# A change to a kernel

A Trainium2 kernel in raw Bass. Each change is traced through the code before it is run; then its result is given, and at the end why.

## The inputs

From the reference program:

~~~python
D_MODEL = 1024
BATCH = 1
SEQ = 512
DEPTH = 2
GRID_W = 64
CTX_LEN = 256
HEAD_DIM = 64
ROPE_THETA = 10000.0
Q_BLOCK = 128
EPS = 1e-6
GLA_HEADS = 4
GLA_DK = 32
GLA_DV = 64
GLA_WIDTH = GLA_HEADS * GLA_DV
GLA_GATE_RANK = 16
GLA_GATE_NORM = 16.0
GLA_CHUNK = 64
MLA_HEADS = 6
MLA_NOPE = 64
MLA_ROPE = 32
MLA_V = 64
MLA_Q_LORA = 256
MLA_KV_LORA = 256
MLA_WIDTH = MLA_HEADS * MLA_V
GQA_HEADS = 6
GQA_KV_HEADS = 2
GQA_GROUP = GQA_HEADS // GQA_KV_HEADS
GQA_WIDTH = GQA_HEADS * HEAD_DIM
D_MIX = GLA_WIDTH + MLA_WIDTH + GQA_WIDTH
GLA_COLS = (GLA_HEADS * GLA_DK, GLA_HEADS * GLA_DK, GLA_WIDTH, GLA_WIDTH, 2 * GLA_GATE_RANK)
MLA_COLS = (MLA_Q_LORA, MLA_KV_LORA, MLA_ROPE, MLA_WIDTH)
GQA_COLS = (GQA_HEADS * HEAD_DIM, GQA_KV_HEADS * HEAD_DIM, GQA_KV_HEADS * HEAD_DIM, GQA_WIDTH)
IN_COLS = GLA_COLS + MLA_COLS + GQA_COLS
D_IN = sum(IN_COLS)
kernel_name = 'hybrid_gla_mla_gqa_diffusion_trunk'
_drawn_inputs = setup_inputs
def setup_inputs(seed: int = 0) -> dict:
    key = jax.random.key(seed)
    ks = jax.random.split(key, 24)
    f32 = jnp.float32
    L = DEPTH
    def nrm(k, shape, s):
        return jax.random.normal(k, shape, f32) * s
    def gain(k, shape):
        return 1.0 + 0.02 * jax.random.normal(k, shape, f32)
    return {
        'x': nrm(ks[0], (BATCH, SEQ, D_MODEL), 1.0),
        'c': nrm(ks[1], (BATCH, D_MODEL), 1.0),
        'ctx': nrm(ks[2], (BATCH, CTX_LEN, D_MODEL), 1.0),
        'c_ctx': nrm(ks[3], (D_MODEL,), 1.0),
        'norm_w': gain(ks[4], (L, D_MODEL)),
        'w_mod': nrm(ks[5], (L, D_MODEL, 3 * D_MODEL), D_MODEL ** -0.5),
        'b_mod': nrm(ks[6], (L, 3 * D_MODEL), 0.01),
        'w_in': nrm(ks[7], (L, D_MODEL, D_IN), D_MODEL ** -0.5),
        'gla_w_a_fwd': nrm(ks[8], (L, GLA_GATE_RANK, GLA_HEADS * GLA_DK), GLA_GATE_RANK ** -0.5),
        'gla_b_a_fwd': nrm(ks[9], (L, GLA_HEADS * GLA_DK), 0.1),
        'gla_w_a_bwd': nrm(ks[10], (L, GLA_GATE_RANK, GLA_HEADS * GLA_DK), GLA_GATE_RANK ** -0.5),
        'gla_b_a_bwd': nrm(ks[11], (L, GLA_HEADS * GLA_DK), 0.1),
        'gla_norm_w': gain(ks[12], (L, GLA_DV)),
        'mla_q_norm_w': gain(ks[13], (L, MLA_Q_LORA)),
        'mla_w_uq': nrm(ks[14], (L, MLA_Q_LORA, MLA_HEADS * (MLA_NOPE + MLA_ROPE)), MLA_Q_LORA ** -0.5),
        'mla_kv_norm_w': gain(ks[15], (L, MLA_KV_LORA)),
        'mla_w_ukv': nrm(ks[16], (L, MLA_KV_LORA, MLA_HEADS * (MLA_NOPE + MLA_V)), MLA_KV_LORA ** -0.5),
        'gqa_q_norm_w': gain(ks[17], (L, HEAD_DIM)),
        'gqa_k_norm_w': gain(ks[18], (L, HEAD_DIM)),
        'w_out': nrm(ks[19], (L, D_MIX, D_MODEL), D_MIX ** -0.5),
        'final_norm_w': gain(ks[20], (D_MODEL,)),
    }
def setup_inputs(seed=0):
    import zlib
    import numpy as np
    out = dict(_drawn_inputs(seed))
    spreads = {}
    factors = {'norm_w': 4.242,
     'b_mod': 3.903,
     'gla_b_a_fwd': 3.726,
     'gla_b_a_bwd': 4.498,
     'gla_norm_w': 8.0,
     'mla_q_norm_w': 8.0,
     'mla_kv_norm_w': 8.0,
     'gqa_q_norm_w': 8.0,
     'gqa_k_norm_w': 8.0,
     'final_norm_w': 2.947}
    for name, (base, spread) in spreads.items():
        noise = np.random.default_rng([zlib.crc32(name.encode()), seed]).standard_normal(out[name].shape)
        drawn = base * np.exp(spread * noise) if base else spread * noise
        out[name] = jnp.asarray(drawn.astype(out[name].dtype))
    for name, factor in factors.items():
        out[name] = (out[name] * factor).astype(out[name].dtype)
    return out
~~~

## The kernel

This version passes the check below. Parts that the changes do not touch are left out, as marked.

~~~python
from contextlib import ExitStack
import numpy as np
import concourse.bass as bass
from concourse import mybir
ALU = mybir.AluOpType
ACT = mybir.ActivationFunctionType
F32 = mybir.dt.float32
F32R = mybir.dt.float32r
BF16 = mybir.dt.bfloat16
I32 = mybir.dt.int32
AX = mybir.AxisListType.X
P = 128
DEPTH = 2
D = 1024
KD = D // P
NC_TOK, NL_TOK = 256, 512
T = NC_TOK + NL_TOK
TILES = T // P
CTX, LAT = (0, NC_TOK), (NC_TOK, NL_TOK)
# ... lines 20 to 22 left out
MLA_H, NOPE, ROPE, LORA = 6, 64, 32, 256
# ... lines 24 to 84 left out
class Tally:
    def __init__(self, before=None):
        self.before = before
# ... lines 88 to 90 left out
    def sem(self, stage):
        if stage not in self.sems:
            self.sems[stage] = self.ctx.enter_context(self.nc.semaphore(stage))
            self.count[stage] = 0
        return self.sems[stage]
    def up(self, stage, *step, by=1):
        s = self.sem(stage)
        self.count[stage] += by
        self.mark[(stage, step)] = self.count[stage]
        return s, by
    def dma(self, stage, *step):
        return self.up(stage, *step, by=16)
    def at(self, stage, *step):
        return self.sem(stage), self.before.mark[(stage, step)] if self.before else 1
    def let_go(self, group, stage, *step):
        self.freed.setdefault(group, []).append((stage, step))
    def bank(self, group):
        return self.before.order.index(group) % RING if self.before else 0
def build(nc, tally, a, out):
    up, dma, at, let_go = tally.up, tally.dma, tally.at, tally.let_go
    with ExitStack() as ctx:
        tally.ctx, tally.nc = ctx, nc
        def sb(name, shape, dt=F32):
            return ctx.enter_context(nc.sbuf_tensor(name, shape, dt))
        def twice(name, shape):
            with nc.sbuf_tensor(name + "_parts", shape, F32R) as parts:
                pass
            return sb(name, shape), parts
        banks = [ctx.enter_context(nc.psum_tensor(f"bank{i}", [P, 512], F32)) for i in range(RING)]
        pv_banks = [ctx.enter_context(nc.psum_tensor(f"pv{i}", [P, 512], F32)) for i in range(2)]
        def ps(*group):
            return banks[tally.bank(group)]
# ... lines 123 to 129 stand in the diff
              for o in (3072, 2048)]
        qbd = [hA[:, 4096 + 512 * d:4608 + 512 * d].rearrange("p (h t) -> p h t", h=4) for d in range(2)]
        Sbd = [hA[:, 5120 + 512 * d:5632 + 512 * d].rearrange("p (c h v) -> p c h v", c=2, h=4)
               for d in range(2)]
        W, w_lo = twice("W", [P, 2, KD, 512])
        XA = sb("XA", [P, TILES * D])
        X = XA[:].rearrange("p (t n) -> p t n", t=TILES)
        Ef = [XA[:, d * T:(d + 1) * T] for d in range(2)]
        ki = [XA[:, (2 + d) * T:(3 + d) * T] for d in range(2)]
        qd = [XA[:, (4 + d) * T:(5 + d) * T] for d in range(2)]
        kd = [XA[:, (6 + d) * T:(7 + d) * T] for d in range(2)]
# ... lines 141 to 143 left out
        YA, y_lo = twice("YA", [P, KD * T])
        xn = YA[:].rearrange("p (t n) -> p t n", t=TILES)
        Y = YA[:].rearrange("p (k t) -> p k t", k=KD)
        glaqk, glaqk_parts = twice("glaqk", [P, 2, T])
        small = sb("small", [P, T])
        cqkv = sb("cqkv", [P, 4, T])
        CQ = cqkv[:].rearrange("p f t -> p (f t)")
        gate = CQ[:, 0:2048].rearrange("p (s n) -> p s n", s=2)
        fnw = CQ[:, 2048:3072]
        gqk, gqk_parts = twice("gqk", [P, 4, T])
        glav, glav_parts = twice("glav", [P, TILES, 256])
# ... lines 155 to 160 stand in the diff
        tz = sb("tz", [P, 2, 512])
        rt = sb("rt", [P, 2, 512])
        cumA = sb("cumA", [P, 2 * T])
        cum = [cumA[:, d * T:(d + 1) * T] for d in range(2)]
        brow = cumA[:, 0:1024].rearrange("p (b n) -> p b n", b=2)
        modrow = cumA[:, 1024:1536]
        w_units = W[:].rearrange("p a k n -> p (a k n)").rearrange("p (b s k n) -> p b s k n", b=2, s=4, k=KD)
# ... lines 168 to 174 stand in the diff
        sel = con[:, C_SEL:C_SEL + 256].rearrange("p (s n) -> p s n", s=2)
        mask = [con[:, c:c + P].bitcast(I32) for c in (C_MF, C_MB)]
        headed = con[:, C_BD:C_BD + GLA_H]
        cosg, sing, tabm = (con[:, c:c + 512] for c in (C_COSG, C_SING, C_TABM))
        ones = sb("ones", [P, P])
        keep = sb("keep", [P, T], BF16)
        eps = sb("eps", [P, 1])
        vec = rt[0:V_ROWS, 0, 0:P]
        vt = sb("vt", [P, V_ROWS])
        vth = sb("vth", [P, V_ROWS])
        ct = sb("ct", [P, 2, 16])
        sc = sb("sc", [P, KD, 32])
        modc = sb("modc", [P, 16, 2])
        mA = sb("mA", [P, KD, 2])
        mB = sb("mB", [P, KD, 2])
        ssx = sb("ssx", [P, TILES])
        rx = sb("rx", [P, TILES])
        dec = sb("dec", [P, 2, NCHUNK])
        on = sq[:, 0, :].rearrange("p (b c) -> p b c", b=2)
        sqo = sq[:, 1, 0:256]
        ss4 = sb("ss4", [P, 2, 4])
# ... lines 196 to 201 stand in the diff
        y_hi, y_lo = (e[:].rearrange("p (k t) -> p k t", k=KD) for e in (y_hi, y_lo))
        h_hi = y_hi
        h_lo = [h_low[:, k, :] for k in range(5)] + [rounded[:, k, :] for k in range(2)] + [y_lo[:, KD - 1, :]]
# ... lines 205 to 209 left out
        heads = list(range(MLA_H + GQA_H))
        def qbs(l):
            return ([(0, 256, 256)] if l < DEPTH - 1 else []) + [(256, 512, T)]
# ... lines 213 to 217 left out
        def lat_of(l):
            return slice(NC_TOK, T) if l == DEPTH - 1 else slice(0, T)
# ... lines 220 to 225 left out
        def prob_reader(l, slot):
            per = sum(nk // P for _, _, nk in qbs(l))
# ... lines 228 to 235 left out
        def _(sp):
            def block_dma(i):
# ... lines 238 to 240 left out
                if i in AFTER_IN:
                    sp.wait_ge(*at("filled", "F", AFTER_IN[i], "z7", LAT))
# ... lines 243 to 245 left out
                sp.dma_start(dst, src[:, :, 512 * b:512 * b + 512]).then_inc(*dma(stage, i))
            def unit_dma(l, u):
# ... lines 248 to 254 left out
                for o, c, n in cols:
                    sp.dma_start(w_units[:, 0, slot, :, o:o + n], src[:, :, c:c + n])\
                        .then_inc(*dma(f"w_unit{slot}", l, u))
            def rows(r, n, src):
                sp.dma_start(vec[r:r + n, :], src).then_inc(*dma("vec_in"))
# ... lines 260 to 268 left out
            for r, name in ((V_GN, "gla_norm_w"), (V_QN, "gqa_q_norm_w"), (V_KN, "gqa_k_norm_w")):
                for half in range(2):
                    sp.dma_start(vec[r:r + 2, half * 64:half * 64 + 64], a[name]).then_inc(*dma("vec_in"))
            sp.dma_start(con[:, C_ID:C_ID + P], a["consts"][:, C_ID:C_ID + P]).then_inc(*dma("ident_in"))
            for t in range(TILES):
                src = a["ctx"][0, t * P:(t + 1) * P, :] if t < 2 else a["x"][0, (t - 2) * P:(t - 1) * P, :]
                sp.dma_start(X[:, t, :], src).then_inc(*dma("x_in", 0))
            for i in range(1, 4):
                block_dma(i)
            sp.dma_start(con[:, P:C_END], a["consts"][:, P:C_END]).then_inc(*dma("con_in"))
# ... lines 279 to 284 left out
        def _(pool):
# ... lines 286 to 289 left out
            pool.memset(vg[:, :, :, 64:128], 1.0).then_inc(*up("pool_init"))
            pool.memset(wa[:], 0.0).then_inc(*up("pool_init", "wa"))
            pool.wait_ge(*at("pool_init", "keep1"))
# ... lines 293 to 304 stand in the diff
                    pool.wait_ge(*at("filled", "ga", l - 1, 1, LAT))
                    pool.wait_ge(*at("filled", "sc", l - 1, heads[-1], 256, TILES - 1))
                pool.dma_start(wa[0:RANK, 0, :], a["gla_w_a_fwd"][l]).then_inc(*dma("wa_in", l))
                pool.dma_start(wa[RANK:2 * RANK, 1, :], a["gla_w_a_bwd"][l]).then_inc(*dma("wa_in", l))
# ... lines 309 to 316 stand in the diff
                for h in range(2):
                    w = w_units[:, 0, 0].rearrange("p k (g b s j) -> p k g b s j", g=4, b=2, s=2)
                    pool.tensor_copy(w[:, :, 3, :, 1 - h, :], w[:, :, 2, :, h, :]).then_inc(*up("swap_kr", l))
                pool.wait_ge(*at("wu_in", l))
# ... lines 321 to 323 left out
                pool.wait_ge(*at("filled", "F", l, "z7", LAT))
                pool.memset(hA[:, 2048:4096], 0.0).then_inc(*up("bd_zero", l))
                def head_ones(b):
                    pool.wait_ge(*at("bd_zero", l))
                    pool.memset(kh[b][96:97, :], 1.0).then_inc(*up("kh_ones", l, b))
                    pool.wait_ge(*at("kr_rope", l))
                    pool.wait_ge(*at("kh_ones", l, b))
                    pool.tensor_copy(kh[b][64:96, :], small[64:96, :]).then_inc(*up("kh_rope", l, b))
                head_ones(0)
                round_k(l, 0)
# ... lines 334 to 341 left out
                            .then_inc(*up("Sbd", l, t, d))
                pool.wait_ge(*at("filled", "o", l, TILES - 1))
                pool.wait_ge(*at("round_k", l, 0))
# ... lines 345 to 354 stand in the diff
                    for s in range(2):
                        pool.dma_start(brow[s:s + 1, b, :], a["b_mod"][l:l + 1, 2048 + 512 * b:2560 + 512 * b])\
# ... lines 357 to 363 stand in the diff
                        pool.wait_ge(*at("k_pad", l, 0, 1))
                    pool.memset(k_low[g][64:96, :].bitcast(F32), 0.0).then_inc(*up("k_pad", l, g, 0))
                    pool.memset(k_low[g][96:97, :].bitcast(F32), 1.0).then_inc(*up("k_pad", l, g, 1))
                pool.wait_ge(*at("k_pad", l, 1, 1))
                for b in range(2):
                    pool.wait_ge(*at("filled", "sc", l, MLA_H + b - 2, 256, TILES - 1))
# ... lines 370 to 377 left out
                pool.wait_ge(*at("pv_filled", l, MLA_H - 1, 256))
                if l == 0:
                    for t in range(TILES):
                        src = a["ctx"][0, t * P:(t + 1) * P, :] if t < 2 else a["x"][0, (t - 2) * P:(t - 1) * P, :]
                        pool.dma_start(X[:, t, :], src).then_inc(*dma("x_back", l))
                else:
                    pool.wait_ge(*at("x_saved", l - 1))
                    for t in range(2, TILES):
                        pool.dma_start(X[:, t, :], x_dram[(t - 2) * P:(t - 1) * P, :]).then_inc(*dma("x_back", l))
                if l == DEPTH - 1:
                    pool.dma_start(fnw, a["final_norm_w"].partition_broadcast(P)).then_inc(*dma("fnw_in"))
                if l < DEPTH - 1:
                    layer_weights(l + 1)
                    for t in range(2, TILES):
                        pool.wait_ge(*at("resid", l, t, 1))
                        pool.dma_start(x_dram[(t - 2) * P:(t - 1) * P, :], X[:, t, :]).then_inc(*dma("x_saved", l))
            for t in range(2, TILES):
                pool.wait_ge(*at("final", t))
                pool.dma_start(out[0, (t - 2) * P:(t - 1) * P, :], X[:, t, :]).then_inc(*dma("stored"))
            pool.wait_ge(*at("stored"))
        @block.scalar
        def _(act):
# ... lines 400 to 402 left out
            def mod_rows(l, b):
                if b < 4:
# ... lines 405 to 407 left out
                    act.activation(modrow, ps("mod", l, b)[:], ACT.Copy).then_inc(*up("modrow", l, b))
                    let_go(("mod", l, b), "modrow", l, b)
                else:
                    for s in range(2):
                        act.wait_ge(*at("filled", "gate", l, b - 4, s))
                        act.activation(gate[:, s, 512 * (b - 4):512 * (b - 3)], ps("gate", l, b - 4, s)[:],
                                       ACT.Copy).then_inc(*up("gate_row", l, b - 4, s))
# ... lines 415 to 440 left out
            for l in range(DEPTH):
# ... lines 442 to 448 left out
                def unit_high(u):
# ... lines 450 to 455 left out
                    act.activation(w_unit_parts[:, 1, slot], w_units[:, 0, slot], ACT.Copy).then_inc(*up("w_high", l, u))
# ... lines 457 to 469 left out
                for item in SEQ:
# ... lines 471 to 492 left out
                    elif item == "ga":
                        for d in range(2):
# ... lines 495 to 499 left out
                            act.wait_ge(*at("g_abs", l, d, LAT))
# ... lines 501 to 537 left out
                    elif item == "kdT":
                        for d in range(2):
                            for half in range(2):
                                act.wait_ge(*at("filled", "kdT", l, d, half))
                                act.wait_ge(*at("gla_factors", l, d))
                                act.activation(kdtok[d][:, 3 * half:3 * half + 3, :],
                                               ps("kdT", l, d, half)[:, 0:384].rearrange("p (t c) -> p t c", t=3),
                                               ACT.Copy).then_inc(*up("kdtok", l, d, half))
                                let_go(("kdT", l, d, half), "kdtok", l, d, half)
                act.preload_act_table_set("natural_log_exp_and_others")
                def o_out(t):
# ... lines 549 to 551 left out
                    act.activation(on[:, t % 2, :], ps("o", l, t)[:, 0:256], ACT.Copy).then_inc(*up("o_copy", l, t))
                    let_go(("o", l, t), "o_copy", l, t)
# ... lines 554 to 559 left out
                def head_in(h):
# ... lines 561 to 563 left out
                    for c in chunks_of("q", l):
                        act.wait_ge(*at("filled", "qp", l, h, c))
                        r = 64 if c == LAT else 96
                        act.activation(qh[b][0:r, c[0]:sum(c)], ps("qp", l, h, c)[0:r, 0:c[1]], ACT.Copy)\
# ... lines 568 to 584 stand in the diff
                        act.activation(k_twice[r][0:64, :], gqk[64 * r:64 * r + 64, 3, :], ACT.Copy)\
                            .then_inc(*up("k_once", l, r))
                    if part == 0:
                        act.wait_ge(*at("gqa_rope", l, 3))
                        act.wait_ge(*at("filled", "sc", l, h - 2, 256, TILES - 1))
                        if g % 2 == 0:
                            if g:
                                act.wait_ge(*at("q_low", l, h - 1))
                            act.activation(rounded[:, 0, lat], gqk[:, g // 2, lat], ACT.Copy)\
                                .then_inc(*up("q_rounded", l, g // 2))
                        act.activation(q_high[b][0:64, lat], src, ACT.Copy).then_inc(*up("q_high", l, h))
                    if part == 2:
                        act.activation(q_both[b][0:64, lat], src, ACT.Copy).then_inc(*up("q_both", l, h))
                def round_q(h):
                    if h >= 1:
                        act.wait_ge(*at("filled", "mx", l, h - 1, 256, TILES - 1, 1))
                    act.wait_ge(*at("q_in", l, h, LAT))
                    act.wait_ge(*at("q_rope", l, h))
                    act.activation(qr[:, lat_of(l)], qh[h % 2][0:96, lat_of(l)], ACT.Copy)\
                        .then_inc(*up("round_q", l, h))
                def recip(h, q0, nq):
# ... lines 606 to 610 left out
                    act.activation(rd[r:r + 64, 0:nq], pv[s:s + 64, 0:nq], ACT.Ln).then_inc(*up("den_ln", l, h, q0))
                    act.wait_ge(*at("den_ln", l, h, q0))
                    act.activation(rd[r:r + 64, 0:nq], rd[r:r + 64, 0:nq], ACT.Exp, scale=-1.0)\
                        .then_inc(*up("recip", l, h, q0))
                    recips.append((l, h, q0))
                def w_high(n, ks):
                    i = W_POS[("out", l, n)]
                    for k in ks:
# ... lines 619 to 628 left out
                        act.activation(w_hi[n][k], W[:, i % 2, k, :], ACT.Copy).then_inc(*up("w_hi", l, n, k))
                def y_high(ks):
                    for k in ks:
                        act.activation(y_hi[:, k, lat_of(l)], Y[:, k, lat_of(l)], ACT.Copy)\
                            .then_inc(*up("y_hi", l, k))
                def neg_max(h):
# ... lines 635 to 641 stand in the diff
                round_q(0)
                for t in out_tiles(l):
                    o_out(t)
# ... lines 645 to 647 left out
                for h in heads:
                    todo = [(q0, nq, kt) for q0, nq, nk in qbs(l) for kt in range(nk // P)]
                    more = h + 1 < len(heads)
                    if more:
                        if h == 0:
                            act.wait_ge(*at("filled", "o", l, TILES - 1))
                        if h + 1 < MLA_H:
# ... lines 655 to 657 left out
                    for j, (q0, nq, kt) in enumerate(todo):
# ... lines 659 to 661 left out
                        act.activation(prob[slot % 4][:, 0:nq], ps("sc", l, h, q0, kt)[:, 0:nq], ACT.Exp,
                                       scale=MLA_SCALE if h < MLA_H else GQA_SCALE)\
                            .then_inc(*up("prob", l, slot))
                        let_go(("sc", l, h, q0, kt), "prob", l, slot)
# ... lines 666 to 668 left out
                        if j == 0 and h + 1 < MLA_H:
                            round_q(h + 1)
                        if j < 2 and more and h + 1 >= MLA_H:
                            gqa_in(h + 1, j + 1)
                        m = mod_of_head(l, h)
                        if m and m[2] < 4 and j == MAX_FROM[l] - 2:
# ... lines 675 to 681 stand in the diff
                            act.wait_ge(*at("y_attn", l, MLA_H - 1, 256))
                            act.wait_ge(*at("y_gla", l, TILES - 1))
                            y_high((0, 1))
# ... lines 685 to 699 left out
        def _(dve):
            dve.wait_ge(*at("filled", "vec"))
            dve.tensor_copy(vt[:], ps("vec")[:, 0:V_ROWS]).then_inc(*up("vec_turned"))
            let_go(("vec",), "vec_turned")
# ... lines 704 to 738 left out
                        dve.wait_ge(*at("filled", "out", l - 1, out_tiles(l - 1)[-1], 1))
# ... lines 740 to 750 left out
            for l in range(DEPTH):
# ... lines 752 to 767 left out
                for item in SEQ:
                    for u in units_split_at(item):
                        unit_low(u)
                    if item == "small":
                        dve.wait_ge(*at("act_proj", l, "small", LAT))
# ... lines 773 to 798 left out
                    elif item[:3] == "tok":
                        for t in [int(item[3])]:
                            dve.wait_ge(*at("glav", l, t))
                            src = ps("tok", l, t)[:, 256:384].rearrange("p (g v) -> p g v", g=2)
                            for half in range(2):
                                dve.tensor_copy(vg[:, t, :, 128 * half:128 * half + 64], src)\
                                    .then_inc(*up("vg", l, t, half))
                            let_go(("tok", l, t), "vg", l, t, 1)
                    elif item == "ga":
                        for d in range(2):
# ... lines 809 to 816 left out
                            dve.wait_ge(*at("g_min", l, d, LAT))
# ... lines 818 to 832 left out
                    elif item == "glamul":
                        dve.wait_ge(*at("act_proj", l, "glaq", LAT))
                        dve.wait_ge(*at("act_proj", l, "glak", LAT))
                        for d in range(2):
# ... lines 837 to 840 left out
                            dve.tensor_copy(dec[:, d, :], Ef[d][:, e:T:CHUNK]).then_inc(*up("gla_dec", l, d))
# ... lines 842 to 863 left out
                    elif item[:4] == "rope":
# ... lines 865 to 871 left out
                        dve.wait_ge(*at("gqa_norm", l, i, LAT))
# ... lines 873 to 890 left out
                def a_in(t, d):
                    dve.wait_ge(*at("filled", "F", l, "z7", LAT))
# ... lines 893 to 929 left out
                def mla_v():
                    dve.wait_ge(*at("vm_ones", l))
                    for t in range(TILES):
                        dve.wait_ge(*at("filled", "vp", l, t))
                        src = ps("vp", l, t)[:, 0:384].rearrange("p (r e v) -> p r e v", r=3, e=2)
# ... lines 935 to 937 left out
                        let_go(("vp", l, t), "vm", l, t, 1)
                def q_rope(h):
                    p = ps("qp", l, h, LAT)
                    dve.wait_ge(*at("q_in", l, h, LAT))
# ... lines 942 to 949 left out
                    let_go(("qp", l, h, LAT), "q_mul", l, h, 1)
# ... lines 951 to 953 left out
                    dve.tensor_tensor(qh[h % 2][64:96, 256:T], rt[64:96, 0, :], rt[64:96, 1, :], ALU.add)\
                        .then_inc(*up("q_rope", l, h))
                def low_parts(h):
                    g, lat = h - MLA_H, lat_of(l)
                    row = 64 * (g % 2)
# ... lines 959 to 965 stand in the diff
                                          rounded[64 * r:64 * r + 64, 1, :].bitcast(F32), ALU.subtract)\
                            .then_inc(*up("k_low", l, r))
# ... lines 968 to 972 left out
                def maxima(h):
                    if h >= 2:
                        dve.wait_ge(*at("filled", "nm", l, h - 2, 256))
                    elif l:
                        dve.wait_ge(*at("filled", "nm", l - 1, 10 + h, 256))
                    for q0, nq, nk in qbs(l):
                        for t in range(q0 // P, (q0 + nq) // P):
                            if q0 == 0:
                                dve.wait_ge(*at("filled", "mx", l, h, q0, t, 0))
                                dve.tensor_reduce(nmx[:, h % 2, t:t + 1], ps("mx", l, h, q0, t, 0)[:, 0:256], AX,
                                                  ALU.max, negate=True).then_inc(*up("part_max", l, h, q0, t, 0))
                                let_go(("mx", l, h, q0, t, 0), "part_max", l, h, q0, t, 0)
                                continue
                            for half in range(2):
                                dve.wait_ge(*at("filled", "mx", l, h, q0, t, half))
                                if h and t == 2 and not half:
                                    dve.wait_ge(*at("neg_max", l, h - 1))
                                dve.tensor_reduce(mxp[:, t, half:half + 1], ps("mx", l, h, q0, t, half)[:, 0:384],
                                                  AX, ALU.max).then_inc(*up("part_max", l, h, q0, t, half))
                                let_go(("mx", l, h, q0, t, half), "part_max", l, h, q0, t, half)
                    dve.wait_ge(*at("part_max", l, h, 256, TILES - 1, 1))
                    dve.tensor_reduce(nmx[:, h % 2, 2:TILES], mxp[:, 2:TILES, :], AX, ALU.max, negate=True)\
                        .then_inc(*up("neg_max", l, h))
                last_y = [None]
                def normalise(h, q0, nq):
# ... lines 998 to 1009 left out
                    dve.tensor_tensor(y, un[r:r + 64, 0:nq], y, ALU.mult).then_inc(*up("y_attn", l, h, q0))
# ... lines 1011 to 1087 left out
        def _(pe):
# ... lines 1089 to 1095 left out
            def close(mm, *group):
                mm.then_inc(*up("filled", *group))
# ... lines 1098 to 1107 left out
            def mod(l, b):
# ... lines 1109 to 1111 left out
                for r in range(2):
                    for j in range(4):
                        k = 4 * r + j
                        mm = pe.matmul(p[32 * j:32 * j + 32, :], sc[:, k, :], W[:, i % 2, k, :], start=(r == 0),
# ... lines 1116 to 1118 left out
            def mod_turn(l, b):
                if b < 4:
                    q = open_("modT", l, b)
                    pe.wait_ge(*at("modrow", l, b))
                    for f in range(4):
                        mm = pe.transpose(q[:, P * f:P * f + P], modrow[:, P * f:P * f + P], ident)
# ... lines 1125 to 1134 left out
            for l in range(DEPTH):
                for k in range(KD):
                    for part, tiles in ((0, (0, 1)), (1, (2, 3, 4, 5))):
                        p = open_("xT", l, k, part)
                        for j, t in enumerate(tiles):
                            pe.wait_ge(*at("xhat", l, t))
                            mm = pe.transpose(p[:, P * j:P * j + P], xn[:, t, P * k:P * k + P], ident)
                        close(mm, "xT", l, k, part)
                for item in SEQ:
                    if item[:3] == "tok":
                        for t in [int(item[3])]:
# ... lines 1146 to 1151 left out
                            for k in range(KD):
                                pe.matmul(o, h_hi[:, k, tok], high[:, :, k, :], start=(k == 0), stop=False)
                                pe.matmul(o, h_hi[:, k, tok], low[:, :, k, :], start=False, stop=False)
                                mm = pe.matmul(o, h_lo[k][:, tok], high[:, :, k, :], start=False, stop=(k == KD - 1))
                            close(mm, "tok", l, t)
                    elif item in UNIT_OF:
# ... lines 1158 to 1160 left out
                        for c in chunks_of(item, l):
                            p = open_("F", l, item, c)
                            for k in range(KD):
# ... lines 1164 to 1167 left out
                                mm = pe.matmul(p[:, 0:c[1]], high[:, k, :], h_lo[k][:, toks], start=False,
                                               stop=(k == KD - 1))
                            close(mm, "F", l, item, c)
                    elif item == "ga":
                        pe.wait_ge(*at("wa_in", l))
                        pe.wait_ge(*at("act_proj", l, "small", LAT))
# ... lines 1174 to 1178 left out
                    elif item[:2] == "ss":
                        j = int(item[2])
                        for c in norm_chunk(item, "q" if j == 0 else "kv", l):
                            p = open_("ss", l, j, c)
                            pe.wait_ge(*at("lora_sq", l, j, c))
                            for f in range(2):
                                mm = pe.matmul(p[:, 0:c[1]], ones[:], sq[:, f, 0:c[1]], start=(f == 0), stop=(f == 1))
                            close(mm, "ss", l, j, c)
                    elif item[:3] == "gss":
                        i = int(item[3])
                        for c in norm_chunk(item, ("gq0", "gq1", "gq2", "gk")[i], l):
                            p = open_("gss", l, i, c)
                            pe.wait_ge(*at("gqa_sq", l, i, c))
                            half = gss_order(l).index((i, c)) % 2
                            close(pe.matmul(p[:, 0:c[1]], blk, sq[:, half, 0:c[1]], start=True, stop=True),
                                  "gss", l, i, c)
                    elif item[:4] == "rope":
                        i = int(item[4])
                        p = open_("rope", l, i)
                        pe.wait_ge(*at("gqa_norm", l, i, LAT))
                        close(pe.matmul(p[:], perm, gqk[:, i, 256:T], start=True, stop=True), "rope", l, i)
                    elif item == "kdT":
                        for d in range(2):
                            pe.wait_ge(*at("gla_kd", l, d))
                            for half in range(2):
                                p = open_("kdT", l, d, half)
                                for j in range(3):
                                    t = 3 * half + j
                                    mm = pe.transpose(p[:, P * j:P * j + P], kd[d][:, t * P:t * P + P], ident)
                                close(mm, "kdT", l, d, half)
                    elif item[:2] == "ds":
                        pe.wait_ge(*at("glav", l, TILES - 1))
                        for d in [int(item[2])]:
                            pe.wait_ge(*at("kdtok", l, d, 1))
                            for par in range(2):
                                p = open_("ds", l, d, par)
                                r = slice(64 * par, 64 * par + 64)
                                for j in range(TILES):
                                    for h in range(GLA_H):
                                        mm = pe.matmul(p[32 * h:32 * h + 32, 64 * j:64 * j + 64],
# ... lines 1219 to 1228 left out
                def gla_o(t):
# ... lines 1230 to 1236 left out
                    for d in range(2):
                        pe.wait_ge(*at("A_masked", l, t, d))
                        for h in range(GLA_H):
                            mm = pe.matmul(p[:, 64 * h:64 * h + 64], Ab[t % 2][d][:, h, :], glav[:, t, 64 * h:64 * h + 64],
                                           start=False, stop=(d == 1), skip_group_check=True)
                    close(mm, "o", l, t)
                def gla_t(t):
                    p = open_("oT", l, t)
                    pe.wait_ge(*at("o_norm", l, t))
                    for f in range(2):
                        mm = pe.transpose(p[:, P * f:P * f + P], on[:, t % 2, P * f:P * f + P], ident)
                    close(mm, "oT", l, t)
                def project_q(h):
                    if h >= MLA_H:
                        return
                    if h == 0:
                        pe.wait_ge(*at("swap_q", l))
                        pe.wait_ge(*at("lora_norm", l, 1, LAT))
                    for c in chunks_of("q", l):
                        p = open_("qp", l, h, c)
                        for f in range(2):
                            mm = pe.matmul(p[:, 0:c[1]], wuq[:, f, h, :], cqkv[:, f, c[0]:sum(c)], start=(f == 0),
# ... lines 1259 to 1270 stand in the diff
                    return [(h, q0, t, half, min(nk, 384)) for q0, nq, nk in qbs(l)
                            for t in range(q0 // P, (q0 + nq) // P) for half in range(-(-nk // 384))]
                def maxes(groups):
                    for h, q0, t, half, n in groups:
                        if h < MLA_H:
                            pe.wait_ge(*at("round_q", l, h))
                            pe.wait_ge(*at("round_k", l, h))
                            q, k = qr, kr
                        else:
                            pe.wait_ge(*at("q_high", l, h))
                            pe.wait_ge(*at("k_once", l, (h - MLA_H) // 3))
                            pe.wait_ge(*at("k_twice", l, (h - MLA_H) // 3))
                            pe.wait_ge(*at("q_pad", l, h % 2))
                            q, k = q_high[h % 2][0:96, :], k_twice[(h - MLA_H) // 3][0:96, :]
                        p = open_("mx", l, h, q0, t, half)
                        close(pe.matmul(p[:, 0:n], q[:, t * P:t * P + P], k[:, n * half:n * half + n],
                                        start=True, stop=True), "mx", l, h, q0, t, half)
                def max_rows(h):
                    pe.wait_ge(*at("neg_max", l, h))
                    for q0, nq, nk in qbs(l):
# ... lines 1291 to 1305 stand in the diff
                pend = []
                def pv(h, q0, nq, kt, nkt, sl):
                    i = pv_index(l, h, q0)
# ... lines 1309 to 1313 left out
                    if h < MLA_H:
                        v = vm[:, kt, h // 2, 64 * e:64 * e + P]
                    else:
                        v = vg[:, kt, (h - MLA_H) // 3, 64 * e:64 * e + P]
# ... lines 1318 to 1320 left out
                    mm = pe.matmul(pv_banks[i % 2][:, 0:nq], v, prob[sl % 4][:, 0:nq], start=(kt == 0),
                                   stop=(kt == nkt - 1))
                    if kt == nkt - 1:
                        mm.then_inc(*up("pv_filled", l, h, q0))
                    else:
                        mm.then_inc(*up("prob_used", l, sl))
# ... lines 1327 to 1343 left out
                for h in heads:
# ... lines 1345 to 1352 left out
                        project_k(h + 1)
                    flush(0)
                    units = [(q0, nq, kt, nk // P) for q0, nq, nk in qbs(l) for kt in range(nk // P)]
# ... lines 1356 to 1362 stand in the diff
                                pe.wait_ge(*at("k_low", l, (h - MLA_H) // 3))
                                pe.wait_ge(*at("k_pad", l, 1, 1))
# ... lines 1365 to 1371 stand in the diff
                            pe.matmul(p[:, 0:nq], k_twice[g][:, keys], q_both[h % 2][:, queries], start=True,
                                      stop=False)
                            mm = pe.matmul(p[:, 0:nq], k_low[g][0:97, keys], q_high[h % 2][0:97, queries],
                                           start=False, stop=True)
                        close(mm, "sc", l, h, q0, kt)
                        pend.append((h, q0, nq, kt, nkt, slot[0]))
# ... lines 1378 to 1388 left out
                for n in range(2):
                    i = W_POS[("out", l, n)]
                    def out_products(p, t, ks):
                        for k in ks:
# ... lines 1393 to 1397 left out
                            mm = pe.matmul(p[:], lo, w_hi[n][k], start=False, stop=(k == KD - 1))
                        return mm
# ... lines 1400 to 1460 left out
~~~

## The check

Each version is built for the chip and then run in the instruction-level simulator with its race detector on. The run must end, and the outputs must be finite and agree with the reference within bounds. A version can fail by a data race, a semaphore race, a deadlock, NaN or inf, wrong values, a read of memory that it has not written, or a refusal by the build. The simulator fills memory that was never written with NaN and refuses most reads of bytes that still belong to an earlier tile. The race detector takes semaphore waits and drains, with what follows from them, as order. Queue order serves between TensorE's matmuls and transposes, except in the row-tile case below; on another engine it does not order a compute instruction's write after an earlier compute instruction's read, whatever the distance. It also counts as data races, when nothing orders them, two engines on one PSUM bank and 32-partition quadrant, reads included; two matmuls from different row tiles of one tiling mode into one bank and quadrant; and two Pool instructions in which different Q7 cores both read or both write the same 16 partitions, the cores being counted from each operand's start partition. A wait on an engine's compute instruction covers its earlier compute instructions. Most reads of SBUF or PSUM bytes last written under another tensor's name are refused, padding included.

## Change 1, to the kernel above

~~~diff
--- before.py
+++ after.py
@@ -123,7 +123,6 @@
         hA, y_hi = twice("hA", [P, KD * T])
         hT = hA[:].rearrange("p (k t) -> p k t", k=KD)
         qh = [hA[:, 2 * i * T:(2 * i + 1) * T] for i in range(2)]
-        kh = [hA[:, (2 * i + 1) * T:(2 * i + 2) * T] for i in range(2)]
         prob = [hA[:, 3072 + 512 * i:3584 + 512 * i] for i in range(4)]
         rd, un = hA[:, 5120:5632], hA[:, 5632:6144]
         Ab = [[hA[:, o + 512 * d:o + 512 * d + 512].rearrange("p (h t) -> p h t", h=4) for d in range(2)]
@@ -155,6 +154,7 @@
         vg = sb("vg", [P, TILES, 2, 192])
         wuq, wuq_parts = twice("wuq", [P, 2, MLA_H, 128])
         wukv, wukv_parts = twice("wukv", [P, 2, MLA_H, 128])
+        w_kv = wukv[:].rearrange("p f h c -> p (f h c)").rearrange("p (f s h c) -> p f s h c", f=2, s=2, h=MLA_H)
         wa = sb("wa", [32, 2, P])
         sq, sq_parts = twice("sq", [P, 2, 512])
         rs = sb("rs", [P, 512])
@@ -168,7 +168,7 @@
         w_unit_parts = w_lo[:].rearrange("p a k n -> p (a k n)").rearrange("p (b s k n) -> p b s k n", b=2, s=4, k=KD)
         h_f32 = XA[:].rearrange("p (k t) -> p k t", k=KD)
         rounded = sb("rounded", [P, 2, T], F32R)
-        h_low = sb("h_low", [P, 5, T], F32R)
+        h_low_f32, h_low = twice("h_low", [P, 5, T])
         qr, kr = rounded[0:96, 0, :], rounded[0:96, 1, :]
         con = sb("con", [P, C_END])
         ident, blk, perm = con[:, C_ID:C_ID + P], con[:, C_BLK:C_BLK + P], con[:, C_PERM:C_PERM + P]
@@ -196,6 +196,7 @@
         mxp = sb("mxp", [P, TILES, 2])
         nmx = sb("nmx", [P, 2, TILES])
         x_dram = nc.dram_tensor("x_between_layers", [NL_TOK, D], F32, kind="Internal").ap()
+        kh = [hA[:, (2 * i + 1) * T:(2 * i + 2) * T] for i in range(2)] + [h_low_f32[:, 0, :]]
         q_both, q_high = ([y_hi[:, (2 * i + o) * T:(2 * i + o + 1) * T] for i in range(2)] for o in range(2))
         k_twice, k_low = ([e[:].rearrange("p f h c -> p (f h c)")[:, o * T:(o + 1) * T]
                            for e in (wuq_parts, wukv_parts)] for o in range(2))
@@ -293,12 +294,12 @@
             pool.memset(keep[:, 0:T:CHUNK], 0.0).then_inc(*up("pool_init", "end"))
             def round_k(l, h):
                 pool.wait_ge(*at("k_in", l, h, LAT))
-                pool.wait_ge(*at("kh_rope", l, h % 2))
+                pool.wait_ge(*at("kh_rope", l, h % 3))
                 if h >= 1:
                     pool.wait_ge(*at("filled", "mx", l, h - 1, 256, TILES - 1, 1))
                 elif l:
                     pool.wait_ge(*at("filled", "out", l - 1, TILES - 1, 1))
-                pool.tensor_copy(kr, kh[h % 2][0:96, :]).then_inc(*up("round_k", l, h))
+                pool.tensor_copy(kr, kh[h % 3][0:96, :]).then_inc(*up("round_k", l, h))
             def layer_weights(l):
                 pool.wait_ge(*at("pool_init", "wa"))
                 if l:
@@ -309,8 +310,9 @@
                 for f in range(2):
                     pool.dma_start(wuq[:, f, :, 0:96], a["mla_w_uq"][l, f * P:(f + 1) * P, :].rearrange(
                         "p (h c) -> p h c", h=MLA_H)).then_inc(*dma("wu_in", l))
-                    pool.dma_start(wukv[:, f, :, :], a["mla_w_ukv"][l, f * P:(f + 1) * P, :].rearrange(
-                        "p (h c) -> p h c", h=MLA_H)).then_inc(*dma("wu_in", l))
+                    for half in range(2):
+                        pool.dma_start(w_kv[:, f, half], a["mla_w_ukv"][l, f * P:(f + 1) * P, :].rearrange(
+                            "p (h s c) -> p s h c", h=MLA_H, s=2)[:, half]).then_inc(*dma("wu_in", l))
             layer_weights(0)
             for l in range(DEPTH):
                 pool.wait_ge(*at("w_unit0", l, 0))
@@ -345,10 +347,11 @@
                 pool.memset(vm[:, :, :, 64:128], 1.0).then_inc(*up("vm_ones", l))
                 pool.wait_ge(*at("vm_ones", l))
                 head_ones(1)
+                head_ones(2)
                 pool.wait_ge(*at("kd_exp", l, 1))
                 if l:
                     pool.wait_ge(*at("modrow_gate", l - 1, 1))
-                pool.wait_ge(*at("kh_rope", l, 1))
+                pool.wait_ge(*at("kh_rope", l, 2))
                 pool.memset(brow, 0.0).then_inc(*up("brow_zero", l))
                 pool.wait_ge(*at("brow_zero", l))
                 for b in range(2):
@@ -357,7 +360,7 @@
                             .then_inc(*dma("brow_in", l))
                 for h in heads[1:MLA_H]:
                     round_k(l, h)
-                pool.wait_ge(*at("filled", "kp", l, MLA_H - 1, LAT))
+                pool.wait_ge(*at("filled", "kp", l, MLA_H - 2, LAT))
                 pool.wait_ge(*at("round_k", l, MLA_H - 1))
                 for g in range(2):
                     if g:
@@ -568,17 +571,19 @@
                             .then_inc(*up("q_in", l, h, c))
                         if c == CTX:
                             let_go(("qp", l, h, c), "q_in", l, h, c)
-                    for c in (CTX, LAT):
+                    for c in (CTX, LAT) if h % 2 == 0 else ():
                         act.wait_ge(*at("filled", "kp", l, h, c))
-                        act.activation(kh[b][0:64, c[0]:sum(c)], ps("kp", l, h, c)[0:64, 0:c[1]], ACT.Copy)\
-                            .then_inc(*up("k_in", l, h, c))
-                        let_go(("kp", l, h, c), "k_in", l, h, c)
+                        for e in range(2):
+                            act.activation(kh[(h + e) % 3][0:64, c[0]:sum(c)],
+                                           ps("kp", l, h, c)[64 * e:64 * e + 64, 0:c[1]], ACT.Copy)\
+                                .then_inc(*up("k_in", l, h + e, c))
+                        let_go(("kp", l, h, c), "k_in", l, h + 1, c)
                 def gqa_in(h, part):
                     g, lat, b = h - MLA_H, lat_of(l), h % 2
                     src = gqk[64 * (g % 2):64 * (g % 2) + 64, g // 2, lat]
                     if part == 1 and g == 0:
                         act.wait_ge(*at("filled", "mx", l, MLA_H - 1, 256, TILES - 1, 1))
-                        act.wait_ge(*at("filled", "kp", l, MLA_H - 1, LAT))
+                        act.wait_ge(*at("filled", "kp", l, MLA_H - 2, LAT))
                         act.activation(rounded[:, 1, :], gqk[:, 3, :], ACT.Copy).then_inc(*up("k_high", l))
                     if part == 1 and g < 2:
                         r = g
@@ -635,7 +640,7 @@
                     for q0, nq, nk in qbs(l):
                         act.wait_ge(*at("filled", "nm", l, h, q0))
                         queries = (qh if h < MLA_H else q_high)[h % 2]
-                        act.activation(queries[96:97, q0:q0 + nq], ps("nm", l, h, q0)[96:97, 0:nq], ACT.Copy)\
+                        act.activation(queries[96:97, q0:q0 + nq], ps("nm", l, h, q0)[0:1, 0:nq], ACT.Copy)\
                             .then_inc(*up("nm_row", l, h, q0))
                         let_go(("nm", l, h, q0), "nm_row", l, h, q0)
                 head_in(0)
@@ -675,7 +680,7 @@
                             mod_rows(*m[1:])
                         if m and m[2] >= 4 and j == MAX_FROM[l] + 1:
                             act.wait_ge(*at("filled", "vp", l, TILES - 1))
-                            act.wait_ge(*at("filled", "kp", l, MLA_H - 1, LAT))
+                            act.wait_ge(*at("filled", "kp", l, MLA_H - 2, LAT))
                             mod_rows(*m[1:])
                         if h == heads[-1] and j == TILES - 1:
                             act.wait_ge(*at("filled", "sc", l, h - 1, 256, TILES - 1))
@@ -959,7 +964,7 @@
                     if g < 2:
                         r = g
                         dve.wait_ge(*at("k_high", l))
-                        dve.wait_ge(*at("filled", "kp", l, MLA_H - 1, LAT))
+                        dve.wait_ge(*at("filled", "kp", l, MLA_H - 2, LAT))
                         dve.tensor_copy(k_twice[r][64:P, :], gqk[64 * r:64 * r + 64, 3, :])\
                             .then_inc(*up("k_twice", l, r))
                         dve.tensor_tensor(k_low[r][0:64, :], gqk[64 * r:64 * r + 64, 3, :],
@@ -1259,12 +1264,12 @@
                                            stop=(f == 1))
                         close(mm, "qp", l, h, c)
                 def project_k(h):
-                    if h >= MLA_H:
+                    if h >= MLA_H or h % 2:
                         return
                     for c in (CTX, LAT):
                         p = open_("kp", l, h, c)
                         for f in range(2):
-                            mm = pe.matmul(p[0:64, 0:c[1]], wukv[:, f, h, 0:64], cqkv[:, 2 + f, c[0]:sum(c)],
+                            mm = pe.matmul(p[:, 0:c[1]], w_kv[:, f, 0, h:h + 2].rearrange("p h c -> p (h c)"), cqkv[:, 2 + f, c[0]:sum(c)],
                                            start=(f == 0), stop=(f == 1))
                         close(mm, "kp", l, h, c)
                 def max_groups(h):
@@ -1291,15 +1296,14 @@
                         p = open_("nm", l, h, q0)
                         for j in range(nq // P):
                             t = q0 // P + j
-                            mm = pe.matmul(p[96:97, P * j:P * j + P], nmx[:, h % 2, t:t + 1], ident, start=True,
-                                           stop=True)
+                            mm = pe.transpose(p[0:1, P * j:P * j + P], nmx[:, h % 2, t:t + 1], ident)
                         close(mm, "nm", l, h, q0)
                 def values(tiles):
                     for t in tiles:
                         p = open_("vp", l, t)
                         for f in range(2):
                             mm = pe.matmul(p[:, 0:384].rearrange("p (h v) -> p h v", h=MLA_H),
-                                           cqkv[:, 2 + f, t * P:t * P + P], wukv[:, f, :, 64:128],
+                                           cqkv[:, 2 + f, t * P:t * P + P], w_kv[:, f, 1],
                                            start=(f == 0), stop=(f == 1))
                         close(mm, "vp", l, t)
                 slot = [0]
@@ -1356,7 +1360,7 @@
                     for j, (q0, nq, kt, nkt) in enumerate(units):
                         if kt == 0:
                             pe.wait_ge(*at("nm_row", l, h, q0))
-                            pe.wait_ge(*at("kh_ones", l, 1))
+                            pe.wait_ge(*at("kh_ones", l, 2))
                             if h >= MLA_H:
                                 pe.wait_ge(*at("q_both", l, h))
                                 pe.wait_ge(*at("q_low", l, h))
@@ -1365,7 +1369,7 @@
                         p = open_("sc", l, h, q0, kt)
                         keys, queries = slice(kt * P, kt * P + P), slice(q0, q0 + nq)
                         if h < MLA_H:
-                            mm = pe.matmul(p[:, 0:nq], kh[h % 2][0:97, keys], qh[h % 2][0:97, queries],
+                            mm = pe.matmul(p[:, 0:nq], kh[h % 3][0:97, keys], qh[h % 2][0:97, queries],
                                            start=True, stop=True)
                         else:
                             g = (h - MLA_H) // 3
~~~

### Trace

1. Hunks in order.
- `kh` moves from after `qh` to after `x_dram`, and gains a third entry, `h_low_f32[:, 0, :]`.
- New view `w_kv` of `wukv`, split (f, s, h, c) = (2, 2, 6, 64).
- `h_low` becomes a `twice` pair, F32 and F32R at one address.
- `round_k` uses `kh[h % 3]` and `kh_rope` `h % 3`.
- The `wukv` load becomes two DMAs per f.
- Pool adds `head_ones(2)`, and the `brow` memset waits on `kh_rope` 2.
- Waits on `kp` of `MLA_H - 1` become `MLA_H - 2` (Pool, ScalarE, VectorE).
- `head_in` copies K only at even h, for heads h and h+1, from PSUM rows 0:64 and 64:128.
- The `nm` row goes to PSUM partition 0 by a transpose, and is copied to row 96.
- `project_k` makes two heads per product, and `values` reads `w_kv[:, f, 1]`.
- Score products use `kh[h % 3]` and wait on `kh_ones` 2.

2. `w_kv` layout. 2·2·6·64 = 1536 = 2·6·128 elements, so the view covers `wukv` exactly. The DMA source "p (h s c) -> p s h c" with `[:, half]` gives [P, 6, 64], matching `w_kv[:, f, half]`. Half 0 is the first 64 columns of each head (K), half 1 the last 64 (V). `w_kv[:, f, 0, h:h + 2]` is 128 contiguous columns, for h = 0, 2, 4. The output has 128 partitions and at most 512 columns, so one bank. Counts for `wu_in` come from `dma()`, which adds 16 per call, and the `wu_in` wait takes the mark of the last. This closes.

3. `h_low` pair. `twice` enters and leaves the F32R tensor, then allocates the F32 one of equal size [P, 5, T]. The space in use does not grow. `h_lo` still uses the F32R name. Does `kh[2]` read bytes under the wrong name? Rows 0:64 are written by ScalarE, 64:96 by `head_ones(2)`'s copy and 96:97 by its memset, all through `h_low_f32`. The score product reads `[0:97]`, under that same name. Closed by the three writers.

4. Is `h_low[:, 0]` still read when `head_ones(2)` writes it? Pool has passed `pool.wait_ge(*at("filled", "o", l, TILES - 1))`. `h_lo` feeds only the `tok` and `F` products of the SEQ loop, issued on TensorE before `gla_o`. The Trainium skill's "PSUM" page says matmuls complete in program order, so those reads are over. Closed by that wait.

5. K rotation. Pair 0 writes `kh[0]`, `kh[1]`; pair 2 writes `kh[2]`, `kh[0]`; pair 4 writes `kh[1]`, `kh[2]`. Head 3 reads `kh[0]`, head 4 `kh[1]`, head 5 `kh[2]`. Indices agree with `h % 3` in `round_k` and in the scores. `k_in` is marked per (head, c), so heads 1, 3, 5 keep their marks. `let_go` names `k_in` of h + 1, the second reader of the bank. Part of `head_in`'s opening waits is left out.

6. When is `kh[1]` first written, and what else lives there? T = 768, so `kh[1]` is `hA[:, 2304:3072]`. `Ab` is built `for o in (3072, 2048)` with `hA[:, o + 512 * d:o + 512 * d + 512]`. So `Ab[1][0]` is 2048:2560 and `Ab[1][1]` is 2560:3072. `kh[1]` overlaps columns 256:512 of `Ab[1][0]` and all of `Ab[1][1]`. Pool also clears the area: `pool.memset(hA[:, 2048:4096], 0.0)` with `bd_zero`.

7. Before the change, `kh[1][0:64]` was written in `head_in(1)`. That call comes under `h == 0` after `act.wait_ge(*at("filled", "o", l, TILES - 1))`, that is, after the last read of `Ab`. After the change, `head_in(0)` runs with e = 1 and writes `kh[1][0:64, c]`. In ScalarE's program, `head_in(0)` stands before `round_q(0)` and before the first `o_out(t)`, so that wait has not been passed.

8. Could TensorE produce `kp` of head 0 only after all `o` products, so that the bank's wait saves the order? TensorE lines 1327 to 1343, where the calls would stand, are left out, but Pool's order decides. Pool runs `head_ones(0)` and then `round_k(l, 0)`, which waits on `at("k_in", l, h, LAT)`, and only then the `Sbd` work for the tiles. Only after that work does Pool wait on `filled o` of the last tile. `k_in` 0 needs `kp` 0 filled. The `Sbd` copies are carried into the GLA output, so the GLA products that need them come after `kp` 0. The copy into `kh[1]` depends only on `kp` 0 and is next on ScalarE. Nothing printed makes it wait for the `Ab` reads.

9. The conflicting accesses in layer 0, partitions 0 to 63:
- Pool memset of 2048:4096, after `filled F z7 LAT`. ScalarE's copy into 2304:3072 has no printed wait on `bd_zero`.
- VectorE writes `Ab[1][d]` for t = 1, 3, 5 (`A_masked`; body left out). The printed wait in `a_in` is only on `z7`.
- TensorE reads `Ab[t % 2][d][:, h, :]` in `gla_o` after waiting on `A_masked`.
Even if an omitted line in `head_in` waits on `bd_zero`, that cannot order the copy against the later `Ab` writes and reads; waiting for these would need `filled o`, which closes a cycle through `k_in`, `round_k(l, 0)` and `Sbd`. The overview page of the Trainium skill says that engines run in parallel and need a semaphore between them. This suspicion does not close: it is a data race.

10. Values would also suffer: K of head 1 could be overwritten by `Ab[1]` before `round_k(l, 1)`, or K could land in the zeroed blocks. The numbers would be finite, and the unordered access comes first.

11. Remaining places. `head_ones(1)` still runs after `filled o`. The moved `kp` waits: `k_twice[0]` and `k_low[0]` share bytes with `wuq`. `kp` 5 used to cover `qp` 5, and `kp` 4 need not. ScalarE and VectorE are still covered by `filled mx` of head 5, through `k_high`. Pool's `k_pad` rests on `round_k` 5, hence `mx` 4, whose place against `qp` 5 lies in left-out lines. That is a possible second race.

12. `nm`. The transpose turns the [P, 1] F32 `nmx` column into [1, 128] at PSUM partition 0. The copy reads `[0:1]` and writes row 96, and both start at quadrant boundaries. Columns P·j for nq = 512 end at 512, one bank. It closes.

13. Deadlock: `kp` 2 is made at h + 1 = 2, when ScalarE's `head_in(2)` needs it, and `kp` 4 likewise. The `kh_ones` 2 wait sits behind `filled o`, as `kh_ones` 1 did. No cycle appears.

14. Weighing: the early write of `kh[1]` into the area of `Ab[1]` is present on every schedule in both layers and is met before any attention score. The `wuq` question is later and uncertain. The forecast is a data race between ScalarE's K copy for head 1 and the `Ab` clears, writes or reads.

Verdict before the run: it fails with a data race (chance of passing: 4 in 100).

### Result

The version failed with a data race.

~~~text
RaceCondition: Single-core race (core 0)
WRITE(hA) without proper synchronization with prior op WRITE(hA) which is Pool instruction #24, but this WRITE is only synchronized with Pool instructions through #23.
Prior Instruction I-226 :  PL Memset wait:S[filled]>=97 out=[dt.float32@hA_set+2048:[[6144, 128], [1, 2048]]] mode=Const constant=0  update:S[bd_zero]++1
Current Instruction I-869 : ACT Activation out=[dt.float32@hA_set+2304:[[6144, 64], [1, 256]]] in=[dt.float32@bank3_set+32768:[[512, 64], [1, 256]], 0, 1, 0] func=ActivationFunctionType.Copy  update:S[k_in]++1
~~~

## Trying a fix

Steps 6 to 9 found it: I-226 clears `hA` 2048:4096, and I-869 is `head_in(0)` copying head 1's CTX keys to 2304. Early-written head 1 needs the `h_low` slot, idle once `kp` 0 fills. Step 11's `k_pad` likely needs `qp` 5.

~~~diff
--- before.py
+++ after.py
@@ -197,5 +197,5 @@
         nmx = sb("nmx", [P, 2, TILES])
         x_dram = nc.dram_tensor("x_between_layers", [NL_TOK, D], F32, kind="Internal").ap()
-        kh = [hA[:, (2 * i + 1) * T:(2 * i + 2) * T] for i in range(2)] + [h_low_f32[:, 0, :]]
+        kh = [hA[:, T:2 * T], h_low_f32[:, 0, :], hA[:, 3 * T:4 * T]]
         q_both, q_high = ([y_hi[:, (2 * i + o) * T:(2 * i + o + 1) * T] for i in range(2)] for o in range(2))
         k_twice, k_low = ([e[:].rearrange("p f h c -> p (f h c)")[:, o * T:(o + 1) * T]
@@ -361,5 +361,5 @@
                 for h in heads[1:MLA_H]:
                     round_k(l, h)
-                pool.wait_ge(*at("filled", "kp", l, MLA_H - 2, LAT))
+                pool.wait_ge(*at("filled", "qp", l, MLA_H - 1, LAT))
                 pool.wait_ge(*at("round_k", l, MLA_H - 1))
                 for g in range(2):
~~~

Head 1 now lands in `h_low`, whose products precede `kp` 0 on TensorE; `hA` 2304:3072 is first written after `filled o`. The three-slot rotation, counts and space stay. Waiting for `qp` 5 protects `wuq`, and `round_k` 5 still implies `kp` 4. The remaining risk is a left-out user of `h_low`, or a left-out opening wait of `head_in` that does not cover the reused slots. Passing is more likely than not. Chance of passing: 77 in 100.

The patched version passed the check.

The run confirms that the slot swap removes the reported race; the patched version was not run on a chip. It cures the fault and keeps pairing, and Pool's new wait puts `k_pad` after `qp` 5, which reads `wuq` bytes that `k_pad` overwrites. That wait, a guess at left-out order, was not tested alone. "first written after `filled o`": only K is; the memset and `Ab[1]` come earlier.

## Why change 1 failed

The deciding rule is the check's: only semaphore waits, drains and what follows from them order two engines. ScalarE and Pool are two queues, so being far apart in program text orders nothing.

Before the change `kh[1]` rows 0:64 were filled for head 1 behind ScalarE's wait on `filled o` of the last tile. That wait comes after Pool's `Sbd` work, hence after the memset.

A chip could compute wrong values: the overview page of the Trainium skill calls unsynced access a real hazard, and K and `Ab[1]` likely overwrite each other (not run).

The trace in hindsight. Steps 6 to 9 decided it and hold. Step 9 lists the reported pair first; the result settles its doubt whether an omitted line waits on `bd_zero`: none covers this copy.

Step 8 rested partly on left-out TensorE lines, but Pool's printed order supports it. Step 11's possible second race on Pool was met in the patched version by a wait on `filled qp` of head 5; whether it was real was not tested. Step 11 did not examine ScalarE's gate copies over `cqkv`, whose wait also moved to `kp` 4; which head they follow is left out. That wait stayed as it was in the patched version, which passed.

To carry over. When a change moves a buffer's first write earlier, as the paired product did for the next head's K, recheck that buffer's earlier users in shared memory: the wait that protected its old, later first write may now stand after the new one.
